# A change to a kernel

A Trainium2 kernel in raw Bass. Each change is traced through the code before it is run; then its result is given, and at the end why.

## The inputs

From the reference program:

~~~python
D_MODEL = 1024
BATCH = 1
SEQ = 512
DEPTH = 2
N_MIXERS = 2
N_CONV = (DEPTH + 1) // 2
N_ATTN = DEPTH // 2
CONV_WIDTH = 31
N_HEADS = 16
HEAD_DIM = D_MODEL // N_HEADS
BLOCK_Q = 128
PEER_HEADS = 8
PEER_DQ = 256
PEER_DQH = PEER_DQ // 2
N_KEYS = 128
N_EXPERTS = N_KEYS * N_KEYS
PEER_TOPK = 16
PEER_CHUNK = 128
ADA_CHUNKS = 6
EPS = 1e-6
kernel_name = 'hybrid_conv_stickbreak_peer_adaln'
_drawn_inputs = setup_inputs
def setup_inputs(seed: int = 0) -> dict:
    key = jax.random.key(seed)
    ks = jax.random.split(key, 24)
    D = D_MODEL
    n = jax.random.normal
    f = jnp.float32
    inv = D ** -0.5
    return {
        'x': n(ks[0], (BATCH, SEQ, D), f),
        'c': n(ks[1], (BATCH, D), f),
        'ada_w': n(ks[2], (DEPTH, D, ADA_CHUNKS * D), f) * (0.5 * inv),
        'ada_b': n(ks[3], (DEPTH, ADA_CHUNKS * D), f) * 0.01,
        'norm_mix_g': 1.0 + 0.02 * n(ks[4], (DEPTH, D), f),
        'norm_ffn_g': 1.0 + 0.02 * n(ks[5], (DEPTH, D), f),
        'cv_w_in': n(ks[6], (N_CONV, D, 2 * D), f) * inv,
        'cv_b_in': n(ks[7], (N_CONV, 2 * D), f) * 0.01,
        'cv_w_dw': n(ks[8], (N_CONV, CONV_WIDTH, D), f) * CONV_WIDTH ** -0.5,
        'cv_b_dw': n(ks[9], (N_CONV, D), f) * 0.01,
        'cv_ln_g': 1.0 + 0.02 * n(ks[10], (N_CONV, D), f),
        'cv_ln_b': n(ks[11], (N_CONV, D), f) * 0.01,
        'cv_w_out': n(ks[12], (N_CONV, D, D), f) * inv,
        'cv_b_out': n(ks[13], (N_CONV, D), f) * 0.01,
        'sb_w_qkv': n(ks[14], (N_ATTN, D, 3 * N_HEADS * HEAD_DIM), f) * inv,
        'sb_w_o': n(ks[15], (N_ATTN, N_HEADS * HEAD_DIM, D), f) * (N_HEADS * HEAD_DIM) ** -0.5,
        'pk_w_q': n(ks[16], (DEPTH, D, PEER_HEADS * PEER_DQ), f) * inv,
        'pk_keys': n(ks[17], (DEPTH, PEER_HEADS, 2, N_KEYS, PEER_DQH), f) * PEER_DQH ** -0.5,
        'pk_u': n(ks[18], (DEPTH, N_EXPERTS, D), f) * inv,
        'pk_v': n(ks[19], (DEPTH, N_EXPERTS, D), f),
        'final_g': 1.0 + 0.02 * n(ks[20], (D,), f),
    }
def setup_inputs(seed=0):
    import zlib
    import numpy as np
    out = dict(_drawn_inputs(seed))
    spreads = {}
    factors = {'norm_mix_g': 2.736,
     'cv_b_in': 4.221,
     'cv_b_dw': 3.205,
     'cv_ln_g': 2.922,
     'cv_ln_b': 4.126,
     'cv_b_out': 3.014,
     'final_g': 2.939}
    for name, (base, spread) in spreads.items():
        noise = np.random.default_rng([zlib.crc32(name.encode()), seed]).standard_normal(out[name].shape)
        drawn = base * np.exp(spread * noise) if base else spread * noise
        out[name] = __import__('jax').numpy.asarray(drawn.astype(out[name].dtype))
    for name, factor in factors.items():
        out[name] = (out[name] * factor).astype(out[name].dtype)
    return out
~~~

## The kernel

This version passes the check below. Parts that the changes do not touch are left out, as marked.

~~~python
from contextlib import ExitStack, contextmanager
import concourse.bass as bass
from concourse import mybir
F32 = mybir.dt.float32
I32 = mybir.dt.int32
U32 = mybir.dt.uint32
ALU = mybir.AluOpType
ACT = mybir.ActivationFunctionType
AX = mybir.AxisListType
P = 128
D = 1024
SEQ = 512
DEPTH = 2
KB = D // P
TILES = SEQ // P
HALF = 2 * P
WIDTH = 31
HEADS = 16
HD = D // HEADS
PAIRS = HEADS // 2
PH = 8
NK = 128
# ... lines 23 to 26 left out
NC = 256
CHUNK = KB * NC
# ... lines 29 to 33 left out
ROUND = NK // ROUNDS
GROUPS = ROUND
GROUP = HALF // GROUPS
# ... lines 37 to 40 left out
for _name, _n in (("c", KB), ("g_mix", DEPTH * KB), ("g_ffn", DEPTH * KB), ("b_in", 2 * KB), ("w_dw", KB * WIDTH),
# ... lines 42 to 45 left out
CHAIN = [("ada", 0, 0, 12), ("ada", 0, 1, 12),
         ("glu", 0, 0, 8), ("out", 0, 0, 4), ("pk", 0, 0, 8),
         ("ada", 1, 0, 12),
         ("glu", 0, 1, 8), ("out", 0, 1, 4), ("pk", 0, 1, 8),
         ("ada", 1, 1, 12),
# ... lines 51 to 57 left out
ADA_CHUNKS = 6 * D // NC
ADA_PART = ADA_CHUNKS // 2
SH1, SC1, G1, SH2, SC2, G2 = range(0, ADA_CHUNKS, D // NC)
class Steps:
    def __init__(self, engine, sem, met):
        self.engine, self.sem, self.met, self.count, self.static = engine, sem, met, 0, 0
    def apart(self):
        self.engine.sem_inc(self.met, 1)
    def __call__(self, instruction):
        instruction.then_inc(self.sem, 1)
        self.count = self.count + 1
        self.static += 1
        self.engine.wait_ge(self.sem, self.count)
    def behind(self, instruction):
        instruction.then_inc(self.sem, 1)
        self.engine.wait_ge(self.sem, self.count)
        self.count = self.count + 1
        self.static += 1
    def settle(self):
        self.engine.wait_ge(self.sem, self.count)
# ... lines 78 to 85 left out
def build(nc, a, out):
    with ExitStack() as ctx:
# ... lines 88 to 91 left out
        def sem(name):
            return ctx.enter_context(nc.semaphore(name))
        x = sb("x", [P, TILES, D])
        mod_rows = sb("mod_rows", [P, 3 * D])
        g1_row, sh2_row, sc2_row = (mod_rows[:, i * D:(i + 1) * D] for i in range(3))
        g2_row = sb("g2_row", [P, D])
        u_rows = sb("u_rows", [P, UR, D])
        v_rows = sb("v_rows", [P, VR, D])
        weights = sb("weights", [P, 2, CHUNK])
        h_rows = sb("h_rows", [P, 2, D])
        h_t = sb("h_t", [P, KB, HALF])
        scratch = sb("scratch", [P, 2 * D + 10 * NK])
        region = sb("region", [P, 2 * ROUND * HALF])
# ... lines 105 to 108 left out
        ada_rows = sb("ada_rows", [ADA_CHUNKS, NC])
        ada_bias = sb("ada_bias", [ADA_CHUNKS, NC])
# ... lines 111 to 137 left out
        gate_sum = sb("gate_sum", [P, PH])
        gate_inv = sb("gate_inv", [P, PH])
        xn = scratch[:, 0:D]
        qs = scratch[:, D:2 * D].rearrange("p (s n) -> p s n", s=2)
        rankings = [scratch[:, 2 * D:], mod_rows[:, D:D + 10 * NK]]
        list_ = [r[:, 0:2 * NK].rearrange("p (c n) -> p c n", c=2) for r in rankings]
# ... lines 144 to 149 stand in the diff
        y = mod_rows[:, 0:D]
        pick_t = mod_rows[:, D:D + 3 * HALF].rearrange("p (m t) -> p m t", m=3)
        e_act = mod_rows[:, 2 * D:2 * D + 2 * HALF].rearrange("p (s t) -> p s t", s=2)
        sub_keys = u_rows[:, 0:2 * PH * NK // D, :].rearrange("p r n -> p (r n)")
        keys_t = region[:, 0:4096].rearrange("p (k t) -> p k t", k=KB)
        values = region[:, 4096:8192].rearrange("p (t n) -> p t n", t=TILES)
        q_t = region[:, 8192:10240].rearrange("p (k t) -> p k t", k=KB)
        beta = region[:, 10240:12288].rearrange("p (e t n) -> p e t n", e=2, t=2)
        stay = region[:, 14336:16384].rearrange("p (e t n) -> p e t n", e=2, t=2)
        a_t = region[:, 12288:14336].rearrange("p (e j q) -> p e j q", e=2, q=HALF)
        scores = region[:, 12288:16384].rearrange("p (t n) -> p t n", t=2)
        PAST = WIDTH - 1
        u_t = region[:, 0:KB * (PAST + HALF)].rearrange("p (k t) -> p k t", k=KB)
        c_t = region[:, 2288:4336].rearrange("p (k t) -> p k t", k=KB)
        c_sq = region[:, 4336:6384].rearrange("p (k t) -> p k t", k=KB)
        gate_sig = region[:, 6384:6896].rearrange("p (s t) -> p s t", s=2)
        ln_rstd = region[:, 6896:7152]
# ... lines 167 to 180 stand in the diff
        cols_in, x_in, b_out_in, g_ffn_in, final_in, keys_in = map(
            sem, ("cols_in", "x_in", "b_out_in", "g_ffn_in", "final_in", "keys_in"))
        consts_ready = sem("consts_ready")
# ... lines 184 to 192 stand in the diff
            sem, ("sig_ready", "conv_ready", "mean_full", "centred", "squared", "var_full", "dev_ready", "normed", "silu_ready"))
        scores_full, scores_ready = map(sem, ("scores_full", "scores_ready"))
        best_ready, exp_ready, picks_ready = map(sem, ("best_ready", "exp_ready", "picks_ready"))
        z_full, sigs_ready, a_ready, a_t_full, a_t_ready, o_full, o_ready = map(
            sem, ("z_full", "sigs_ready", "a_ready", "a_t_full", "a_t_ready", "o_full", "o_ready"))
        idx_staged = sem("idx_staged")
        u_in = [sem(f"u_in{i}") for i in range(UR)]
        v_in = [sem(f"v_in{i}") for i in range(VR)]
        u_used, v_used = sem("u_used"), sem("v_used")
        dots_ready, gelu_ready, acts_ready, x_peer = map(sem, ("dots_ready", "gelu_ready", "acts_ready", "x_peer"))
        utab_in = [sem(f"utab_in{i}") for i in range(2)]
        vtab_in = [sem(f"vtab_in{i}") for i in range(2)]
        picks_t_full, picks_t_ready, hots_ready, gates_full, gates_ready = map(
            sem, ("picks_t_full", "picks_t_ready", "hots_ready", "gates_full", "gates_ready"))
        e_dots_full, e_gelu_ready, e_act_ready, vtab_used, e_out_full = map(
            sem, ("e_dots_full", "e_gelu_ready", "e_act_ready", "vtab_used", "e_out_full"))
        act_steps, dve_steps, pool_steps = sem("act_steps"), sem("dve_steps"), sem("pool_steps")
        pool_waits_met, dve_waits_met = sem("pool_waits_met"), sem("dve_waits_met")
        out_ready, stored = sem("out_ready"), sem("stored")
# ... lines 212 to 215 left out
        def half_no(l, h):
            return 2 * l + h
        def norm_no(l, h, which, tt):
            return (half_no(l, h) * 2 + which) * 2 + tt
        N_NORMS = 4 * 2 * DEPTH
        PK = {(l, h): half_no(l, h) * 8 for l in range(DEPTH) for h in range(2)}
# ... lines 222 to 230 stand in the diff
            src = {("ada", l, part): a[f"ada{l}"][part * ADA_PART:(part + 1) * ADA_PART] for l in range(DEPTH) for part in range(2)}
            for h in range(2):
                src |= {("glu", 0, h): a["w_in"], ("out", 0, h): a["w_out"], ("qkv", 1, h): a["w_qkv"],
                        ("out", 1, h): a["w_o"], ("pk", 0, h): a["pk0"], ("pk", 1, h): a["pk1"]}
            def tables(l, before):
                def block_in(i, s, first):
                    n = i + dense_no(l, 0)
                    sp.wait_ge(*((acc_full, before - 1 + s) if first else (e_dots_full, n - 1)))
                    sp.dma_start(weights[:, s, 0:D], a["u_t"][bass.ds(i + l * NK, 1), :, :].rearrange("a p n -> p (a n)")
# ... lines 240 to 242 left out
                    sp.dma_start(weights[:, s, D:2 * D], a["pk_v"][bass.ds((i + l * NK) * NK, NK), :]).then_inc(vtab_in[s], 16)
# ... lines 244 to 248 left out
            for at, (stage, l, h, count) in enumerate(CHAIN):
# ... lines 250 to 257 left out
                for s in range(2):
                    if before is None:
                        load(s, s, None, 0)
                    elif stage == "qkv" and h == 0:
# ... lines 262 to 268 left out
                if stage == "ada" and h == 0:
                    if l:
                        sp.wait_ge(ada_ready, l)
                    sp.dma_start(ada_bias[:, :], a["ada_b"][l, :].rearrange("(i n) -> i n", n=NC)).then_inc(bias_in, 16)
# ... lines 273 to 275 left out
                if (stage, h) == ("ada", 0) and l == 0 or (stage, h) == ("qkv", 0):
                    if l:
                        sp.wait_ge(e_act_ready, l * NK)
                    sp.dma_start(g_ffn_row, a["g_ffn"][l, :].partition_broadcast(P)).then_inc(g_ffn_in, 16)
# ... lines 280 to 282 left out
                if (stage, l, h) in (("ada", 1, 1), ("pk", 1, 1)):
                    tables(0 if stage == "ada" else 1, base + count)
            sp.wait_ge(e_act_ready, DEPTH * NK)
            sp.dma_start(final_row, a["final_g"].partition_broadcast(P)).then_inc(final_in, 16)
            for t in range(TILES):
                sp.wait_ge(out_ready, t + 1)
                sp.dma_start(out[t * P:(t + 1) * P, :], x[:, t, :]).then_inc(stored, 16)
            sp.wait_ge(stored, 16 * TILES)
        @block.gpsimd
        def _(pool):
# ... lines 293 to 304 left out
            steps(nc.gpsimd.memset(ones_mean[:, :], 1.0 / D))
# ... lines 306 to 309 left out
            pool.sem_inc(u_used, U_CREDIT)
            pool.sem_inc(v_used, V_CREDIT)
# ... lines 312 to 336 left out
            for q in range(2 * DEPTH):
# ... lines 338 to 349 left out
        def _(pe):
            pe.sem_inc(acc_free, CREDIT)
            pe.sem_inc(scores_ready, CREDIT)
            pe.sem_inc(gates_ready, CREDIT)
# ... lines 354 to 362 left out
            def by_token(lhs):
                def product(s, i):
                    for tt in range(2):
                        for k in range(KB):
                            last = nc.tensor.matmul(acc[s][:, tt * NC:(tt + 1) * NC], lhs(k, tt),
                                                    weights[:, s, k * NC:(k + 1) * NC], start=k == 0, stop=k == KB - 1)
                    return last
                return product
            def by_channel(s, i):
                for c in range(2):
                    for k in range(KB):
                        last = nc.tensor.matmul(acc[s][:, c * HALF:(c + 1) * HALF],
                                                weights[:, s, k * NC + c * P:k * NC + (c + 1) * P], h_t[:, k, :],
                                                start=k == 0, stop=k == KB - 1)
                return last
            def norm(l, h, which):
                for tt in range(2):
# ... lines 380 to 383 left out
                    for g in range(2):
                        for j in range(4):
                            k = 4 * g + j
                            last = nc.tensor.transpose(mid[g][:, j * P:(j + 1) * P], xn[:, k * P:(k + 1) * P], ident[:, :])
                        last.then_inc(xn_t_full, 1)
            def ada(l, part):
# ... lines 390 to 396 stand in the diff
                    window = ADA_CHUNKS - 1 - n
                    for k in range(KB):
                        last = nc.tensor.matmul(out_e[0][0:ADA_CHUNKS, 0:NC], c_pad[:, k, window:window + ADA_CHUNKS],
                                                weights[:, i % 2, k * NC:(k + 1) * NC], start=n + k == 0,
                                                stop=n == ADA_CHUNKS - 1 and k == KB - 1)
# ... lines 402 to 422 stand in the diff
                pe.wait_ge(h_t_ready, norm_no(0, h, 0, 1) + 1)
                chunks("glu", 0, h, by_channel)
                pe.wait_ge(conv_ready, h + 1)
                for k in range(KB):
                    last = nc.tensor.matmul(mid[0][:, 0:HALF], ones_mean[:, :], c_t[:, k, :], start=k == 0, stop=k == KB - 1)
                last.then_inc(mean_full, 1)
                pe.wait_ge(squared, h + 1)
                for k in range(KB):
                    last = nc.tensor.matmul(mid[1][:, 0:HALF], ones_mean[:, :], c_sq[:, k, :], start=k == 0, stop=k == KB - 1)
                last.then_inc(var_full, 1)
                pe.wait_ge(silu_ready, h + 1)
                chunks("out", 0, h, by_token(lambda k, tt: c_t[:, k, tt * P:(tt + 1) * P]))
            def attention(h):
# ... lines 436 to 439 left out
                        pe.wait_ge(weights_in[s], i * 16 + (base // 2 + 1) * 16)
                        pe.wait_ge(acc_free, i * 2 + (base + s + 1))
                        by_channel(s, i).then_inc(acc_full, 1)
                with pe.Fori(0, 2) as i:
                    for s in range(2):
                        base = BASE["qkv", 1, h] + 8
# ... lines 446 to 451 stand in the diff
                def logits(head, tt):
                    p, e = head // 2, head % 2
                    unit = (h * HEADS + head) * 2 + tt
                    if unit >= 4:
                        pe.wait_ge(sigs_ready, unit - 3)
                    nc.tensor.matmul(zed[e][tt][:, 0:keys_seen(tt)], q_t[e * HD:(e + 1) * HD, p, tt * P:(tt + 1) * P],
# ... lines 458 to 461 left out
                for head in range(HEADS):
# ... lines 463 to 466 left out
                    for tt in range(2):
# ... lines 468 to 471 left out
                        for j in range(keys_seen(tt) // P):
                            last = nc.tensor.transpose(acc[tt][:, j * P:(j + 1) * P], beta[:, e, tt, j * P:(j + 1) * P], ident[:, :])
                        last.then_inc(a_t_full, 1)
# ... lines 475 to 478 left out
                    for j in range(blocks):
                        q0 = 0 if j < blocks - 1 else P
                        last = nc.tensor.matmul(mid[e][:, q0:HALF], values[:, j, p * P:(p + 1) * P], a_t[:, e, j, q0:HALF],
                                                start=j == 0, stop=j == blocks - 1)
                    last.then_inc(o_full, 1)
                pe.wait_ge(o_ready, (h + 1) * HEADS)
                chunks("out", 1, h, by_token(lambda k, tt: q_t[:, k, tt * P:(tt + 1) * P]))
            def select(l, h):
# ... lines 487 to 489 left out
                def score(s, i):
# ... lines 491 to 493 left out
                    for tt in range(2):
                        for c in range(2):
                            at = tt * 2 * NK + c * NK
                            last = nc.tensor.matmul(mid[s][:, at:at + NK], qs[:, s, c * HALF + tt * P:c * HALF + (tt + 1) * P],
                                                    sub_keys[:, bass.ds(i * (2 * NK) + c * NK, NK)], start=True, stop=True)
                    last.then_inc(scores_full, 1)
# ... lines 500 to 507 left out
                    pe.wait_ge(weights_in[0], i * 16 + (base // 2 + 2) * 16)
                    pe.wait_ge(acc_free, i * 2 + (base + 3))
                    by_channel(0, i).then_inc(acc_full, 1)
                    score(1, i * 2 + 1)
                project(3, 1)
                score(0, 6)
# ... lines 514 to 519 stand in the diff
                        at = m * HALF + tt * P
                        last = nc.tensor.transpose(mid[at // 512][:, at % 512:at % 512 + P], src, ident[:, :])
                last.then_inc(picks_t_full, 1)
                pe.wait_ge(picks_t_ready, l + 1)
                pe.wait_ge(ada_taken, 2)
                for c in range(4):
                    nc.tensor.matmul(out_e[c][:, :], zero_row[0:1, :], zero_row[0:1, 0:1].to_broadcast([1, 512]), start=True, stop=False)
                def gates_group(i, s):
# ... lines 528 to 530 left out
                    for t in range(GROUP):
                        last = nc.tensor.matmul(mid[s][:, t * ROUND:(t + 1) * ROUND], hot2[:, s, t, :], hot1[:, s, t, :],
                                                start=True, stop=True)
                    last.then_inc(gates_full, 1)
                def u_block(pair, s):
# ... lines 536 to 539 left out
                    for k in range(KB):
                        last = nc.tensor.matmul(acc[s][:, 0:HALF], weights[:, s, k * P:(k + 1) * P], h_t[:, k, :],
                                                start=k == 0, stop=k == KB - 1)
                    last.then_inc(e_dots_full, 1)
                def v_block(pair, s):
                    pe.wait_ge(vtab_in[s], pair * 16 + (dense_no(l, 0) // 2 + 1) * 16)
                    pe.wait_ge(e_act_ready, pair * 2 + (dense_no(l, 0) + s + 1))
                    for tt in range(2):
                        for c in range(2):
                            last = nc.tensor.matmul(out_e[2 * tt + c][:, :], e_act[:, s, tt * P:(tt + 1) * P],
                                                    weights[:, s, D + c * 512:D + (c + 1) * 512], start=False, stop=False)
                    last.then_inc(vtab_used, 1)
# ... lines 552 to 564 left out
                u_block(NK // 2 - 1, 1)
                v_block(NK // 2 - 1, 0)
                v_block(NK // 2 - 1, 1)
                for c in range(4):
                    last = nc.tensor.matmul(out_e[c][:, :], zero_row[0:1, :], zero_row[0:1, 0:1].to_broadcast([1, 512]), start=False, stop=True)
                last.then_inc(e_out_full, 1)
# ... lines 571 to 580 stand in the diff
                    select(*at)
                elif what == "peer":
                    peer(at[0])
        @block.scalar
        def _(act):
            steps = Steps(act, act_steps, None)
            act.wait_ge(consts_ready, 1)
            act.wait_ge(cols_in, 16)
            nc.scalar.activation(c_act[:, :], col("c"), ACT.Silu).then_inc(c_silu_ready, 1)
            def roots(n, t, xn_free):
# ... lines 591 to 594 left out
                nc.scalar.activation(root[:, :], sumsq[:, :], ACT.Sqrt, scale=1.0 / D, bias=eps_col[:, :]).then_inc(root_ready, 1)
                act.wait_ge(rstd_ready, n + 1)
            def scaled(t):
                nc.scalar.activation(xn[:, :], x[:, t, :], ACT.Copy, scale=rstd[:, t % 2:t % 2 + 1]).then_inc(xn_ready, 1)
            def norm(l, h, which):
                if which:
                    act.wait_ge(acc_free, acc_done("out", l, h))
# ... lines 602 to 608 stand in the diff
                    rows_made = 2 * l + (tt * which if h == 0 else 2)
                    if tt == 0:
                        roots(n // 2, 2 * h, (h_rows_ready, rows_made) if rows_made else None)
                    elif rows_made:
                        act.wait_ge(h_rows_ready, rows_made)
                    scaled(2 * h + tt)
                    for g in range(2):
                        act.wait_ge(xn_t_full, 2 * n + g + 1)
                        for j in range(4):
                            k = 4 * g + j
                            last = nc.scalar.activation(h_t[:, k, tt * P:(tt + 1) * P], mid[g][:, j * P:(j + 1) * P], ACT.Identity,
                                                        scale=mod_cols[:, 2 * which + 1, k:k + 1],
                                                        bias=mod_cols[:, 2 * which, k:k + 1])
                    last.then_inc(h_t_ready, 1)
            def conv(h):
                base = BASE["glu", 0, h]
                with act.Fori(0, 4) as i:
                    for s in range(2):
                        act.wait_ge(acc_full, i * 2 + (base + s + 1))
                        nc.scalar.activation(gate_sig[:, s, :], acc[s][:, HALF:2 * HALF], ACT.Sigmoid,
# ... lines 629 to 632 left out
                nc.scalar.activation(ln_rstd, mid[1][:, 0:HALF], ACT.Sqrt, bias=eps_col[:, :]).then_inc(dev_ready, 1)
                act.wait_ge(normed, h + 1)
                for k in range(KB):
                    last = nc.scalar.activation(c_t[:, k, :], c_t[:, k, :], ACT.Silu, scale=col("ln_g", k), bias=col("ln_b", k))
                last.then_inc(silu_ready, 1)
            def attention(h):
                base = BASE["qkv", 1, h]
                for kind in range(3):
                    with act.Fori(0, 2) as i:
                        for s in range(2):
                            act.wait_ge(acc_full, i * 2 + (base + 4 * kind + s + 1))
                            two = acc[s][:, :].rearrange("p (c t) -> p c t", c=2)
                            if kind == 0:
                                to = q_t[:, bass.ds(i * 4 + 2 * s, 2), :]
                            elif kind == 1:
                                to = keys_t[:, bass.ds(i * 4 + 2 * s, 2), h * HALF:(h + 1) * HALF]
                            else:
                                to = values[:, 2 * h:2 * h + 2, bass.ds(i * (2 * NC) + s * NC, NC)]
                            nc.scalar.activation(to, two, ACT.Copy).then_inc(acc_free, 1)
                if h:
                    exps(1, 0)
                act.wait_ge(picks_ready, TILES + 2 * h)
                def sigmoids(head, e):
                    for tt in range(2):
                        n = (2 * h + tt + 1) * P
                        act.wait_ge(z_full, (head + h * HEADS) * 2 + (tt + 1))
                        for to, sign in ((stay, -1), (beta, 1)):
                            last = nc.scalar.activation(to[:, e, tt, 0:n], zed[e][tt][:, 0:n], ACT.Sigmoid, scale=sign * HD ** -0.5)
                        last.then_inc(sigs_ready, 1)
                def head_out(head, p, e, more):
                    if more:
                        sigmoids(head + 1, 1 - e)
                    for tt in range(2):
                        n = (2 * h + tt + 1) * P
                        act.wait_ge(a_t_full, (head + h * HEADS) * 2 + (tt + 1))
                        nc.scalar.activation(a_t[:, e, 0:n // P, tt * P:(tt + 1) * P],
                                             acc[tt][:, 0:n].rearrange("p (j q) -> p j q", q=P), ACT.Copy).then_inc(a_t_ready, 1)
                    act.wait_ge(o_full, head + (h * HEADS + 1))
                    nc.scalar.activation(q_t[e * HD:(e + 1) * HD, bass.ds(p, 1), :],
                                         mid[e][e * HD:(e + 1) * HD, 0:HALF].unsqueeze(1), ACT.Copy).then_inc(o_ready, 1)
# ... lines 673 to 678 left out
            def select(l, h):
# ... lines 680 to 682 left out
                def take_q(i, s):
                    act.wait_ge(acc_full, i + (base + 1))
                    nc.scalar.activation(qs[:, s, :], acc[s][:, :], ACT.Copy).then_inc(acc_free, 1)
                def take_scores(i, s):
                    act.wait_ge(scores_full, i + (PK[l, h] + 1))
                    nc.scalar.activation(scores[:, :, bass.ds(i * (2 * NK), 2 * NK)],
                                         mid[s][:, :].rearrange("p (t n) -> p t n", t=2), ACT.Copy).then_inc(scores_ready, 1)
# ... lines 690 to 707 left out
            def peer(l):
                act.wait_ge(picks_t_full, l + 1)
                nc.scalar.activation(pick_t[:, 0:2, :].rearrange("p m t -> p (m t)"), mid[0][:, :], ACT.Copy)
                nc.scalar.activation(pick_t[:, 2, :], mid[1][:, 0:HALF], ACT.Copy).then_inc(picks_t_ready, 1)
                def take_gates(g, i, s):
                    act.wait_ge(gates_full, i * 2 + ((l * ROUNDS + g) * GROUPS + s + 1))
                    nc.scalar.activation(gates_t[:, g % 2, :, bass.ds(i * (2 * GROUP) + s * GROUP, GROUP)],
                                         mid[s][:, 0:GROUP * ROUND].rearrange("p (t i) -> p i t", t=GROUP), ACT.Copy
# ... lines 716 to 720 left out
                for g in range(ROUNDS):
# ... lines 722 to 724 left out
                    def blocks(b):
                        for n in range(PER_BATCH):
                            act.wait_ge(e_dots_full, b * PER_BATCH + (dense_no(l, g) + n + 1))
                            nc.scalar.activation(e_act[:, n % 2, :], acc[n % 2][:, 0:HALF], ACT.Gelu).then_inc(e_gelu_ready, 1)
# ... lines 729 to 733 left out
                            row_gelu(q, b + 1)
                    else:
                        with act.Fori(0, BATCHES // 2 - 1) as b:
                            blocks(b)
                            row_gelu(q, b + (first + 1))
                        blocks(BATCHES // 2 - 1)
# ... lines 740 to 747 stand in the diff
                        act.wait_ge(out_ready, t)
                    scaled(t)
            def ada(l):
                act.wait_ge(acc_full, BASE["ada", l, 1] + ADA_PART)
                nc.scalar.activation(ada_rows[:, :], out_e[0][0:ADA_CHUNKS, 0:NC], ACT.Copy).then_inc(ada_taken, 1)
            for what, *at in ORDER:
                if what == "ada" and at[1]:
                    ada(at[0])
                elif what == "mix":
# ... lines 757 to 760 left out
                elif what == "sel":
# ... lines 762 to 765 left out
                elif what == "peer":
                    peer(at[0])
                elif what == "final":
                    final()
        @block.vector
        def _(dve):
            steps = Steps(dve, dve_steps, dve_waits_met)
            tt_op, ts_op = nc.vector.tensor_tensor, nc.vector.tensor_scalar
            stt_op = nc.vector.scalar_tensor_tensor
# ... lines 775 to 778 left out
                nc.vector.reciprocal(rstd[:, :], root[:, :]).then_inc(rstd_ready, 1)
            def ada(l):
                if l == 0:
                    dve.wait_ge(c_silu_ready, 1)
                    steps(nc.vector.memset(c_pad[:, :, :], 0.0))
                    nc.vector.tensor_copy(c_pad[:, :, ADA_CHUNKS - 1:ADA_CHUNKS], c_act[:, :].unsqueeze(2)).then_inc(c_pad_ready, 1)
# ... lines 785 to 791 stand in the diff
                    for r in range(2):
                        steps(nc.vector.tensor_copy(mod_cols[:, to + r, :].rearrange("p (k c) -> p k c", c=2), columns[:, m + r]))
                at = l * KB
                steps(stt_op(out=mod_cols[:, 1, :], in0=mod_cols[:, 1, :], scalar=1.0, in1=col("g_mix", at, KB),
# ... lines 796 to 811 stand in the diff
                    for tt in range(2):
                        n = norm_no(l, h, which, tt)
                        dve.wait_ge(xn_ready, n + 1)
                        steps(tt_op(h_rows[:, tt, :], xn[:, :], sc2_row, ALU.mult))
                        tt_op(h_rows[:, tt, :], h_rows[:, tt, :], sh2_row, ALU.add).then_inc(h_rows_ready, 1)
            def residual(l, h):
                base = BASE["out", l, h]
                with steps.loop(2, 2) as i:
                    for s in range(2):
                        dve.wait_ge(acc_full, i * 2 + (base + s + 1))
                        at = bass.ds(i * (2 * NC) + s * NC, NC)
                        both = y_tmp[:, :].rearrange("p (t n) -> p t n", t=2)
                        steps(tt_op(both, acc[s][:, :].rearrange("p (t n) -> p t n", t=2),
                                    g1_row[:, at].unsqueeze(1).to_broadcast([P, 2, NC]), ALU.mult))
                        to = x[:, 2 * h:2 * h + 2, at]
                        tt_op(to, to, both, ALU.add).then_inc(acc_free, 1)
                        dve.wait_ge(acc_free, i * 2 + (base + CREDIT + s + 1))
            def conv(h):
# ... lines 830 to 835 left out
                for tt in range(2):
                    steps(tt_op(x[:, 2 * h + tt, :], x[:, 2 * h + tt, :], b_out_row, ALU.add))
                base = BASE["glu", 0, h]
                with steps.loop(4, 2 * WIDTH) as i:
                    for s in range(2):
# ... lines 841 to 843 left out
                        stt_op(out=region[:, bass.ds(row, HALF)], in0=acc[s][:, 0:HALF], scalar=col("b_in", i * 2 + s),
                               in1=gate_sig[:, s, :], op0=ALU.add, op1=ALU.mult).then_inc(acc_free, 1)
                    dve.wait_ge(acc_free, i * 2 + (base + CREDIT + 2))
                    for j in range(WIDTH):
                        for s in range(2):
                            row = i * (2 * (PAST + HALF)) + s * (PAST + HALF)
                            to = region[:, bass.ds(i * (2 * HALF) + (2288 + s * HALF), HALF)]
                            seen = region[:, bass.ds(row + j, HALF)]
                            tap = col("w_dw", i * (2 * WIDTH) + (s * WIDTH + j))
                            if j == 0:
                                steps.behind(ts_op(to, seen, tap, col("b_dw", i * 2 + s), ALU.mult, ALU.add))
                            else:
                                steps.behind(stt_op(out=to, in0=seen, scalar=tap, in1=to, op0=ALU.mult, op1=ALU.add))
                steps.settle()
                dve.sem_inc(conv_ready, 1)
                dve.wait_ge(mean_full, h + 1)
                wide = [P, KB, HALF]
                tt_op(c_t, c_t, mid[0][:, 0:HALF].unsqueeze(1).to_broadcast(wide), ALU.subtract).then_inc(centred, 1)
                dve.wait_ge(dev_ready, h + 1)
                steps(nc.vector.reciprocal(ln_rstd, ln_rstd))
                tt_op(c_t, c_t, ln_rstd.unsqueeze(1).to_broadcast(wide), ALU.mult).then_inc(normed, 1)
                residual(0, h)
            def attention(h):
                def head_weights(head, e):
                    keys = [(2 * h + tt + 1) * P for tt in range(2)]
                    for tt, n in enumerate(keys):
                        dve.wait_ge(sigs_ready, head * 2 + (h * HEADS * 2 + tt + 1))
                        own = slice(n - P, n)
                        steps.behind(tt_op(stay[:, e, tt, own], stay[:, e, tt, own], not_past[:, :], ALU.max))
                        steps.behind(tt_op(beta[:, e, tt, own], beta[:, e, tt, own], keep_past[:, :], ALU.mult))
                    for tt, n in enumerate(keys):
                        steps.behind(nc.vector.tensor_tensor_scan(
                            out=stay[:, e, tt, 0:n][:, ::-1], data0=stay[:, e, tt, 0:n][:, ::-1], data1=stay[:, e, tt, 0:n][:, ::-1],
                            initial=1.0, op0=ALU.mult, op1=ALU.bypass))
                    for tt, n in enumerate(keys):
                        if tt:
                            steps.settle()
                        tt_op(beta[:, e, tt, 0:n - 1], beta[:, e, tt, 0:n - 1], stay[:, e, tt, 1:n], ALU.mult).then_inc(a_ready, 1)
# ... lines 882 to 885 left out
            def select(l, h):
# ... lines 887 to 889 left out
                def rank(head):
                    def both(step, *at):
                        for tt in range(2):
                            steps.behind(step(tt, *at))
                    def both_apart(step, *at):
                        for tt in range(2):
                            steps.apart()
                            steps.behind(step(tt, *at))
# ... lines 898 to 909 left out
                    both(lambda tt: tt_op(cand[tt][:, :].rearrange("p (i k) -> p i k", i=TOPK),
                                          top[:, tt, 0, :].unsqueeze(2).to_broadcast([P, TOPK, TOPK]),
                                          top[:, tt, 1, :].unsqueeze(1).to_broadcast([P, TOPK, TOPK]), ALU.add))
# ... lines 913 to 922 left out
                    both(lambda tt: tt_op(onehot[tt], place_f[:, tt, :, :].unsqueeze(3).to_broadcast(sixteens),
                                          iota16[:, :].unsqueeze(1).unsqueeze(1).to_broadcast(sixteens), ALU.is_equal))
                    both(lambda tt: tt_op(onehot[tt], onehot[tt], top_f[:, tt, :, :].unsqueeze(2).to_broadcast(sixteens),
                                          ALU.mult))
                    both(lambda tt: nc.vector.tensor_reduce(best_of[:, tt, :, :], onehot[tt], axis=AX.X, op=ALU.add))
                    here = bass.ds(head * TOPK, TOPK)
                    if h == 0:
                        both(lambda tt: ts_op(pre_idx[:, tt, :], best_of[:, tt, 0, :], float(NK), float(l * NK * NK),
                                              ALU.mult, ALU.add))
                        both(lambda tt: tt_op(pick_idx[:, tt, here], pre_idx[:, tt, :], best_of[:, tt, 1, :], ALU.add))
# ... lines 933 to 940 left out
                steps.settle()
                for tt in range(2):
                    j = 2 * half_no(l, h) + tt
                    gates = pick_gate[:, h, tt, :].rearrange("p (h k) -> p h k", h=PH)
                    tt_op(gates, best_all[:, tt, :, :], best_all[:, tt, :, 0:1].to_broadcast([P, PH, TOPK]), ALU.subtract
                          ).then_inc(best_ready, 1)
                    dve.wait_ge(exp_ready, j + 1)
                    steps(nc.vector.tensor_reduce(gate_sum[:, :], gates, axis=AX.X, op=ALU.add))
                    steps(nc.vector.reciprocal(gate_inv[:, :], gate_sum[:, :]))
                    tt_op(gates, gates, gate_inv[:, :].unsqueeze(2).to_broadcast([P, PH, TOPK]), ALU.mult
                          ).then_inc(picks_ready, 1)
            def u_dot(q, b, r):
                dve.wait_ge(u_in[r], (b + q * BATCHES) * 16 + 16)
                stt_op(out=u_rows[:, r, :], in0=u_rows[:, r, :], scalar=1.0, in1=h_rows[:, q % 2, :], op0=ALU.mult, op1=ALU.mult,
                       accum_out=dots[:, bass.ds(b * BATCH + r, 1)]).then_inc(u_used, 1)
            def dots_done(q, b):
                dve.wait_ge(u_used, (b + q * BATCHES) * BATCH + (BATCH + U_CREDIT))
                dve.sem_inc(dots_ready, 1)
            def weigh(q, b):
                dve.wait_ge(gelu_ready, b + (q * BATCHES + 1))
                at = bass.ds(b * BATCH, BATCH)
                tt_op(acts[:, at], acts[:, at], pick_gate[:, 0, q % 2, at], ALU.mult).then_inc(acts_ready, 1)
                dve.wait_ge(acts_ready, b + (q * BATCHES + 1))
            def v_add(q, b, r):
# ... lines 965 to 967 left out
                stt_op(out=y[:, :], in0=v_rows[:, r % VR, :], scalar=acts[:, bass.ds(b * BATCH + r, 1)], in1=y[:, :],
                       op0=ALU.mult, op1=ALU.add).then_inc(v_used, 1)
            def add_peer(source, t, c):
                half = slice(c * 512, (c + 1) * 512)
                steps(tt_op(y_tmp[:, :], source, g2_row[:, half], ALU.mult))
                steps(tt_op(x[:, t, half], x[:, t, half], y_tmp[:, :], ALU.add))
            def peer(l):
                dve.wait_ge(picks_t_ready, l + 1)
                def hots(g, i, s):
                    dve.wait_ge(gates_ready, i * 2 + ((l * ROUNDS + g) * GROUPS + s + 1))
                    for t in range(GROUP):
                        token = i * (2 * GROUP) + (s * GROUP + t)
                        ts_op(hot2[:, s, t, :], iota_keys[:, :], pick_t[:, 1, bass.ds(token, 1)],
                              pick_t[:, 2, bass.ds(token, 1)], ALU.is_equal, ALU.mult)
                    wide = [P, GROUP, ROUND]
                    steps(tt_op(hot1[:, s, :, :], iota_keys[:, g * ROUND:(g + 1) * ROUND].unsqueeze(1).to_broadcast(wide),
                                pick_t[:, 0, bass.ds(i * (2 * GROUP) + s * GROUP, GROUP)].unsqueeze(2).to_broadcast(wide),
                                ALU.is_equal))
                    dve.sem_inc(hots_ready, 1)
# ... lines 987 to 993 left out
                for g in range(ROUNDS):
# ... lines 995 to 998 left out
                    def four(b, after):
                        weigh(q, b + first)
                        for n in range(PER_BATCH):
                            dve.wait_ge(e_gelu_ready, b * PER_BATCH + (dense_no(l, g) + n + 1))
                            tt_op(e_act[:, n % 2, :], e_act[:, n % 2, :],
                                  region[:, bass.ds(b * (PER_BATCH * HALF) + (g % 2 * ROUND + n) * HALF, HALF)], ALU.mult
# ... lines 1005 to 1016 left out
                            four(b, (q, b + 1))
                    else:
                        with steps.loop(BATCHES // 2 - 1, per) as b:
                            four(b, (q, b + (first + 1)))
                        four(BATCHES // 2 - 1, (q + 1, 0) if q % 2 == 0 else None)
# ... lines 1022 to 1032 stand in the diff
                    if t % 2 == 0:
                        reciprocal_root((N_NORMS + t) // 2)
                    dve.wait_ge(xn_ready, N_NORMS + t + 1)
                    tt_op(x[:, t, :], xn[:, :], final_row, ALU.mult).then_inc(out_ready, 1)
# ... lines 1037 to 1047 stand in the diff
                    select(*at)
                elif what == "peer":
                    peer(at[0])
                elif what == "final":
                    final()
def kernel(**inputs):
# ... lines 1054 to 1057 left out
    def chunked(w):
        n = w.shape[1]
        return np.ascontiguousarray(w.reshape(KB, P, n // NC, NC).transpose(2, 1, 0, 3)).reshape(n // NC, P, CHUNK)
    def column(v):
        return v.reshape(-1, P).T
    w_in = a["cv_w_in"][0].reshape(D, 2, KB, P).transpose(0, 2, 1, 3).reshape(D, 2 * D)
    arrays = {
# ... lines 1065 to 1067 left out
        "pk_u": a["pk_u"].reshape(DEPTH * NK * NK, D), "pk_v": a["pk_v"].reshape(DEPTH * NK * NK, D),
# ... lines 1069 to 1073 left out
    arrays["u_t"] = a["pk_u"].reshape(DEPTH * NK, NK, KB, P).transpose(0, 3, 2, 1).reshape(DEPTH * NK, P, D)
    for l in range(DEPTH):
        arrays[f"ada{l}"] = chunked(a["ada_w"][l])
# ... lines 1077 to 1084 left out
    out = nc.dram_tensor("out", (SEQ, D), F32, kind="ExternalOutput").ap()
    build(nc, aps, out)
    got = run_bass_kernel_spmd(nc, [feeds], core_ids=[0])
    return got.results[0]["out"].reshape(1, SEQ, D)
~~~

## The check

Each version is built for the chip and then run in the instruction-level simulator with its race detector on. The run must end, and the outputs must be finite and agree with the reference within bounds. A version can fail by a data race, a semaphore race, a deadlock, NaN or inf, wrong values, a read of memory that it has not written, or a refusal by the build. The simulator fills memory that was never written with NaN and refuses most reads of bytes that still belong to an earlier tile. The race detector takes semaphore waits and drains, with what follows from them, as order. Queue order serves between TensorE's matmuls and transposes, except in the row-tile case below; on another engine it does not order a compute instruction's write after an earlier compute instruction's read, whatever the distance. It also counts as data races, when nothing orders them, two engines on one PSUM bank and 32-partition quadrant, reads included; two matmuls from different row tiles of one tiling mode into one bank and quadrant; and two Pool instructions in which different Q7 cores both read or both write the same 16 partitions, the cores being counted from each operand's start partition. A wait on an engine's compute instruction covers its earlier compute instructions. Most reads of SBUF or PSUM bytes last written under another tensor's name are refused, padding included.

## Change 1, to the kernel above

~~~diff
--- before.py
+++ after.py
@@ -144,6 +144,7 @@
         rest = [r[:, 2 * NK:4 * NK] for r in rankings]
         cand = [r[:, 4 * NK:6 * NK] for r in rankings]
         onehot = [r[:, 6 * NK:10 * NK].rearrange("p (c i k) -> p c i k", c=2, i=TOPK) for r in rankings]
+        y_tmps = scratch[:, 2 * D:3 * D].rearrange("p (c n) -> p c n", c=2)
         y_tmp = scratch[:, 2 * D + 512:3 * D]
         hot2 = scratch[:, 0:2 * GROUP * NK].rearrange("p (s t n) -> p s t n", s=2, t=GROUP)
         hot1 = scratch[:, 2 * GROUP * NK:2 * GROUP * (NK + ROUND)].rearrange("p (s t n) -> p s t n", s=2, t=GROUP)
@@ -167,14 +168,13 @@
         b_out_row = region[:, 7168:8192]
         sh1_row = region[:, 0:1024]
         sc1_row = region[:, 1024:2048]
-        g_ffn_row = region[:, 2048:3072]
+        g_ffn_row = region[:, 15360:16384]
         final_row = region[:, 0:1024]
         gates_t = region[:, :].rearrange("p (g i t) -> p g i t", g=2, t=HALF)
         out_e = [ps(f"out_e{i}") for i in range(4)]
         acc = [ps("acc0"), ps("acc1")]
         mid = [ps("mid0"), ps("mid1")]
         zed = [out_e[0:2], out_e[2:4]]
-        wide = out_e + acc + mid
         def col(name, i=None, n=1):
             at, size = COLS[name]
             return cols[:, at:at + size] if i is None else cols[:, bass.ds(i + at, n)]
@@ -184,9 +184,9 @@
         weights_in = [sem(f"weights_in{i}") for i in range(2)]
         bias_in = sem("bias_in")
         acc_full, acc_free = sem("acc_full"), sem("acc_free")
-        c_silu_ready, c_pad_ready, ada_full, ada_taken, ada_ready, cols_full, rows_full, mod_ready, rows_ready = map(
-            sem, ("c_silu_ready", "c_pad_ready", "ada_full", "ada_taken", "ada_ready", "cols_full", "rows_full", "mod_ready",
-                  "rows_ready"))
+        c_silu_ready, c_pad_ready, ada_taken, ada_ready, cols_full, rows_full, mod_ready, rows_ready, rows_done = map(
+            sem, ("c_silu_ready", "c_pad_ready", "ada_taken", "ada_ready", "cols_full", "rows_full", "mod_ready",
+                  "rows_ready", "rows_done"))
         root_ready, rstd_ready, xn_ready, xn_t_full, h_t_ready, h_rows_ready = map(
             sem, ("root_ready", "rstd_ready", "xn_ready", "xn_t_full", "h_t_ready", "h_rows_ready"))
         sig_ready, conv_ready, mean_full, centred, squared, var_full, dev_ready, normed, silu_ready = map(
@@ -222,9 +222,9 @@
         block = ctx.enter_context(nc.Block())
         def dense_no(l, g, i=0):
             return (l * ROUNDS + g) * ROUND + i
-        ORDER = [("ada", 0, 0), ("ada", 0, 1), ("spread", 0), ("mix", 0, 0), ("sel", 0, 0), ("ada", 1, 0), ("mix", 0, 1),
+        ORDER = [("ada", 0, 0), ("ada", 0, 1), ("mix", 0, 0), ("sel", 0, 0), ("ada", 1, 0), ("mix", 0, 1),
                  ("sel", 0, 1), ("ada", 1, 1), ("peer", 0),
-                 ("spread", 1), ("mix", 1, 0), ("sel", 1, 0), ("mix", 1, 1), ("sel", 1, 1), ("peer", 1), ("final",)]
+                 ("mix", 1, 0), ("sel", 1, 0), ("mix", 1, 1), ("sel", 1, 1), ("peer", 1), ("final",)]
         @block.sync
         def _(sp):
             sp.dma_start(cols[:, :], a["cols"]).then_inc(cols_in, 16)
@@ -390,7 +390,7 @@
                 pe.wait_ge(c_pad_ready, 1)
                 base = BASE["ada", l, part]
                 if l and part == 0:
-                    pe.wait_ge(ada_taken, l)
+                    pe.wait_ge(rows_ready, 8 * l)
                 for i in range(ADA_PART):
                     n = part * ADA_PART + i
                     pe.wait_ge(weights_in[i % 2], (base + i) // 2 * 16 + 16)
@@ -402,21 +402,22 @@
                     last.then_inc(acc_full, 1)
                 pe.wait_ge(acc_free, base + CREDIT)
                 pe.sem_inc(acc_free, ADA_PART)
-            def spread(l):
+            def spread_columns(l):
                 pe.wait_ge(ada_ready, l + 1)
-                if l:
-                    pe.wait_ge(x_peer, 4 * l)
                 for c in range(2):
                     last = nc.tensor.matmul(mid[0][:, c * ADA_CHUNKS:(c + 1) * ADA_CHUNKS], ada_rows[:, c * P:(c + 1) * P],
                                             ident[0:ADA_CHUNKS, 0:ADA_CHUNKS], start=True, stop=True)
                 last.then_inc(cols_full, 1)
+            def spread_rows(l):
+                if l:
+                    pe.wait_ge(x_peer, 4 * l)
                 for m, first in enumerate((G1, SH2, SC2, G2)):
                     for c in range(D // NC):
-                        to = wide[2 * m + c // 2][:, c % 2 * NC:(c % 2 + 1) * NC]
+                        if m >= 2 and c % 2 == 0:
+                            pe.wait_ge(rows_ready, 8 * l + 2 * (m - 2) + c // 2 + 1)
                         pick = ident[0:ADA_CHUNKS, first + c:first + c + 1].to_broadcast([ADA_CHUNKS, P])
-                        if m == 3 and c == 0:
-                            pe.wait_ge(mod_ready, l + 1)
-                        last = nc.tensor.matmul(to, pick, ada_rows[:, :], start=True, stop=True)
+                        last = nc.tensor.matmul(out_e[2 * (m % 2) + c // 2][:, c % 2 * NC:(c % 2 + 1) * NC], pick, ada_rows[:, :],
+                                                start=True, stop=True)
                         if c % 2:
                             last.then_inc(rows_full, 1)
             def conv(h):
@@ -446,6 +447,7 @@
                         pe.wait_ge(weights_in[s], i * 16 + (base // 2 + 1) * 16)
                         pe.wait_ge(acc_free, i * 2 + (base + s + 1))
                         by_token(lambda k, tt: h_t[:, k, tt * P:(tt + 1) * P])(s, i).then_inc(acc_full, 1)
+                pe.wait_ge(rows_done, DEPTH)
                 pe.wait_ge(acc_free, acc_done("qkv", 1, h))
                 def keys_seen(tt):
                     return (2 * h + tt + 1) * P
@@ -514,6 +516,7 @@
                 score(1, 7)
             def peer(l):
                 pe.wait_ge(picks_ready, 4 * (l + 1))
+                pe.wait_ge(mod_ready, 2)
                 for m in range(3):
                     for tt in range(2):
                         src = pick_key[:, tt, m, :] if m < 2 else pick_gate[:, 1, tt, :]
@@ -571,10 +574,12 @@
             for what, *at in ORDER:
                 if what == "ada":
                     ada(*at)
-                elif what == "spread":
-                    spread(at[0])
+                    if at[1]:
+                        spread_columns(at[0])
                 elif what == "mix":
                     norm(at[0], at[1], 0)
+                    if at[1] == 0:
+                        spread_rows(at[0])
                     conv(at[1]) if at[0] == 0 else attention(at[1])
                 elif what == "sel":
                     norm(at[0], at[1], 1)
@@ -602,7 +607,7 @@
                 elif l == 0:
                     act.wait_ge(x_in, 16)
                 else:
-                    act.wait_ge(x_peer, 4)
+                    act.wait_ge(x_peer, 2 + 2 * h)
                 act.wait_ge(mod_ready, l + 1)
                 for tt in range(2):
                     n = norm_no(l, h, which, tt)
@@ -740,8 +745,8 @@
                         if q % 2 == 0:
                             row_gelu(q + 1, 0)
             def final():
-                act.wait_ge(x_peer, 2 * TILES)
                 for t in range(TILES):
+                    act.wait_ge(x_peer, 2 * TILES - (2 if t < 2 else 0))
                     if t % 2 == 0:
                         roots((N_NORMS + t) // 2, t, (out_ready, t) if t else None)
                     else:
@@ -785,7 +790,7 @@
                 dve.wait_ge(ada_taken, l + 1)
                 dve.wait_ge(bias_in, 16 * (l + 1))
                 tt_op(ada_rows[:, :], ada_rows[:, :], ada_bias[:, :], ALU.add).then_inc(ada_ready, 1)
-            def spread(l):
+            def spread_columns(l):
                 dve.wait_ge(cols_full, l + 1)
                 columns = mid[0][:, 0:2 * ADA_CHUNKS].rearrange("p (c m k) -> p m k c", c=2, m=6)
                 for to, m in ((0, 0), (2, 3)):
@@ -796,16 +801,18 @@
                              op0=ALU.add, op1=ALU.mult))
                 stt_op(out=mod_cols[:, 3, :], in0=mod_cols[:, 3, :], scalar=1.0, in1=col("g_ffn", at, KB),
                        op0=ALU.add, op1=ALU.mult).then_inc(mod_ready, 1)
+            def spread_rows(l):
                 rows = [g1_row, sh2_row, sc2_row, g2_row]
                 for i in range(8):
                     dve.wait_ge(rows_full, 8 * l + i + 1)
-                    nc.vector.tensor_copy(rows[i // 2][:, i % 2 * 512:(i % 2 + 1) * 512], wide[i][:, :]).then_inc(rows_ready, 1)
+                    nc.vector.tensor_copy(rows[i // 2][:, i % 2 * 512:(i % 2 + 1) * 512], out_e[i % 4][:, :]).then_inc(rows_ready, 1)
                 dve.wait_ge(rows_ready, 8 * (l + 1))
                 if l == 0:
                     dve.wait_ge(b_out_in, 16)
                     steps(tt_op(b_out_row, b_out_row, g1_row, ALU.mult))
                 dve.wait_ge(g_ffn_in, 16 * (l + 1))
-                steps(stt_op(out=sc2_row, in0=sc2_row, scalar=1.0, in1=g_ffn_row, op0=ALU.add, op1=ALU.mult))
+                stt_op(out=sc2_row, in0=sc2_row, scalar=1.0, in1=g_ffn_row, op0=ALU.add, op1=ALU.mult).then_inc(rows_done, 1)
+                dve.wait_ge(rows_done, l + 1)
             def norm(l, h, which):
                 reciprocal_root(norm_no(l, h, which, 0) // 2)
                 if which and h == 0:
@@ -1022,11 +1029,16 @@
                         dve.wait_ge(v_used, (q + 1) * PICKS + V_CREDIT)
                         for c in range(2):
                             add_peer(y[:, c * 512:(c + 1) * 512], q % 2, c)
+                dve.sem_inc(x_peer, 2)
                 dve.wait_ge(e_out_full, l + 1)
                 for tt in range(2):
                     for c in range(2):
-                        add_peer(out_e[2 * tt + c][:, :], 2 + tt, c)
-                dve.sem_inc(x_peer, 4)
+                        steps.behind(tt_op(y_tmps[:, c, :], out_e[2 * tt + c][:, :], g2_row[:, c * 512:(c + 1) * 512], ALU.mult))
+                    for c in range(2):
+                        half = slice(c * 512, (c + 1) * 512)
+                        steps.behind(tt_op(x[:, 2 + tt, half], x[:, 2 + tt, half], y_tmps[:, c, :], ALU.add))
+                steps.settle()
+                dve.sem_inc(x_peer, 2)
             def final():
                 dve.wait_ge(final_in, 16)
                 for t in range(TILES):
@@ -1037,11 +1049,11 @@
             for what, *at in ORDER:
                 if what == "ada" and at[1]:
                     ada(at[0])
-                elif what == "spread":
-                    spread(at[0])
+                    spread_columns(at[0])
                 elif what == "mix":
                     if at[1] == 0:
                         norm(at[0], 0, 0)
+                        spread_rows(at[0])
                     conv(at[1]) if at[0] == 0 else attention(at[1])
                 elif what == "sel":
                     norm(at[0], at[1], 1)
~~~

### Trace

1. Hunks, in order.
- `y_tmps` is added: scratch[2048:3072] as two 512 columns. The old `y_tmp` is its second half.
- `g_ffn_row` moves to region[15360:16384], and `wide` goes.
- `ada_full` is dropped and `rows_done` added.
- ORDER loses "spread".
- PE `ada` waits `rows_ready` 8l. `spread` splits into columns (mid[0]) and rows (out_e only).
- PE attention waits `rows_done` 2. PE `peer` waits `mod_ready` 2.
- PE dispatch: columns after ada part 1, rows after the first norm.
- ACT waits on `x_peer` become 2+2h, and 6 or 8 in `final`.
- DVE has the same split. The end of `peer` uses `y_tmps` and `behind`, with two increments of 2.

2. Sizes. The region is 2*ROUND*HALF = 16384, since `scores` ends there and `gates_t` fills it. So ROUND = 32, ROUNDS = 4, GROUP = 8. hot2 is scratch[0:2048], hot1 is scratch[2048:2560], and xn is scratch[0:1024]. No buffer grows. The printed code uses neither `wide` at build level nor `ada_full` any more; the `wide` lists in DVE are local.

3. Could the rows in out_e collide with their copies? For l=0, m=0 writes out_e[0], out_e[1] and m=1 writes out_e[2], out_e[3]. m=2, c=0 waits `rows_ready` 1 before out_e[0]; c=2 waits 2 before out_e[1]. m=3 waits 3 and 4 for out_e[2] and out_e[3]. DVE copy i reads `out_e[i % 4]` after `rows_full` i+1 and raises `rows_ready` to i+1. Each bank is thus rewritten only after its copy. For l=1 the values are 9 to 12. Two `start=True` matmuls share a bank in disjoint columns; per the Trainium skill's PSUM page, `start` clears written bits and not data, and nothing accumulates here. Banks and counts agree.

4. Is out_e free before the rows? For l=0, out_e[0] held the ada sums, and ACT read them before `ada_taken`. DVE waits that before `ada_ready`, which PE waits in `spread_columns`. For l=1 PE waits `x_peer` 4, which DVE raises after `steps.settle()` over all out_e reads.

5. Layer 1's ada sums sit in out_e[0] from ("ada",1,0) to ("ada",1,1). PE enters after `rows_ready` 8, so all layer 0 copies are read. In between, conv and select write acc and mid; the zed logits come only in layer 1. The later peer seed waits `ada_taken` 2.

6. mid[0] at `spread_columns(1)`. Earlier readers are ACT's `take_scores` of sel(0,1). PE waits `ada_ready` 2, which follows ACT's `ada_taken` 2, later on ACT than those reads. DVE then reads from the 48 columns until `mod_ready` 2. PE's next write to mid[0] is the peer transposes, behind `pe.wait_ge(mod_ready, 2)`. For l=0 the next write is the norm's transposes of xn. ACT makes xn after `mod_ready` 1; PE's own wait on xn is in left-out lines of `norm`, where data flow needs it and the diff changes nothing.

7. Does the early `spread_columns(1)` overwrite mod_cols that ACT still reads? ACT's last layer 0 read is in norm(0,1,1), ahead of its ada(1) copy. DVE has waited `ada_taken` 2. The write comes after.

8. `x_peer` 2 now lets ACT start norm(1,0,0) while DVE finishes tiles 2 and 3. ACT reads x tiles 0 and 1. Both were stored by `add_peer`, whose `steps` waits for each instruction, before `dve.sem_inc(x_peer, 2)`. DVE meanwhile writes x tiles 2 and 3 only.
xn lies over hot2. ACT itself waited `gates_full` for the last group in `take_gates`, so PE's reads of hot2 are over, and DVE's writes came before those.
Body lines 591 to 594 of `roots` are left out, so its discarded output cannot be placed from the print; the printed user of these bytes is xn.

9. h_t in that early norm: PE read it in the u_blocks of peer(0). ACT writes it after `xn_t_full`, raised by later PE transposes. acc likewise: PE's first qkv write follows ACT's norm, itself behind ACT's gelu reads. The transposes go to mid, while DVE is on out_e, so no bank is shared.

10. Could ACT's early attention writes touch live gates? q_t at 8192:10240 and keys_t at 0:4096 lie over gates_t, which DVE reads in `four`. Those reads precede the `add_peer` steps of the last round, and `x_peer` 2 follows them. The same holds for values.

11. `g_ffn_row` at 15360:16384 is gates_t with g=1, i=28 to 31, the very last blocks. Sync waits `e_act_ready` 128 before the layer 1 DMA. That count belongs to the multiply that reads i=31 (its increment target is on a left-out line, but PE waits it per block), so the bytes are dead. DVE reads the row after `g_ffn_in` 32. Its next writer is ACT into `stay` (14336:16384), after `z_full`; PE issues logits after `rows_done` 2, which is raised on the DVE instruction that reads the row. In layer 0 scores come only after residual, later on DVE. Moving off 2048:3072 also removes an overlap with keys_t, which ACT may now write during `spread_rows(1)`.

12. mod_rows at `spread_rows(1)`. sc2_row lies over e_act, read by PE's v_blocks; DVE waited `e_out_full`. sh2_row lies over pick_t, whose DVE reads precede waited steps. g1_row lies over y, read by waited `add_peer` steps. g2_row's reads end at `settle`. The copies are waited for at `rows_ready` 16 before use.

13. `y_tmps` with `behind`: each call issues, then waits for all earlier ones. Call them A (y0), B (y1), C (x from y0), D (x from y1), then E to H for tt=1. Before C, the wait after B gives A. Before D, the wait after C gives B. E rewrites y0: the wait after D gives C. F rewrites y1: the wait after E gives D. G and H have E and F. `settle` gives H before the second increment. y0 overlaps hot1, whose PE reads ended before `e_out_full`. Each multiply has one PSUM input, which VectorE allows.

14. Semaphore totals: peer(0) gives x_peer 2 then 4, and peer(1) 6 then 8. ACT waits 2 (h=0), 4 (h=1), 6 (t<2), 8 (t≥2). All are reached, and only DVE increments. In `final`, DVE writes x tile 0 only after finishing its peer code.

15. Cycles: in mix(0,0) ACT runs roots after `mod_ready` 1; DVE answers with `rstd_ready` before `spread_rows`. PE's norm needs ACT only, then PE and DVE trade rows. DVE's `g_ffn_in` and `b_out_in` come from Sync loads; layer 1's needs `e_act_ready` 128, already met in peer(0). PE's `rows_done` wait follows its own row matmuls. No cycle forms. ada_rows is rewritten by ACT(1) only after `acc_full` from PE instructions later than `spread_rows(0)`.

16. Weighing. No fault was found. The riskiest new access is ACT's early xn and q_t writing after `x_peer` 2, closed by the waited `add_peer` steps before `dve.sem_inc(x_peer, 2)` and by ACT's own `gates_full` waits. The residual doubt lies in left-out lines, `roots` above all. The forecast is that this version passes.

Verdict before the run: it passes the check (chance of passing: 85 in 100).

### Result

The version passed the check.

## Why change 1 passed

A near version failed with a data race:

~~~text
RaceCondition: Single-core race (core 0)
WRITE(region) without proper synchronization with prior op READ(region) which is DVE instruction #3290, but this WRITE is only synchronized with DVE instructions through #3289.
Prior Instruction I-13101 : DVE TensorScalarPtr wait:S[g_ffn_in]>=32 out=[dt.float32@mod_rows_set+2048:[[3072, 128], [1, 1024]]] in=[dt.float32@mod_rows_set+2048:[[3072, 128], [1, 1024]], 1, dt.float32@region_set+15360:[[16384, 128], [1, 1024]]] op0=AluOpType.add reverse0=False op1=AluOpType.mult reverse1=False apply_transpose=False is_tensor_scalar_addr=False is_scalar_tensor_tensor=True is_tensor_tensor_scan=False negate_second_output=False  update:S[dve_steps]++1
[cut]
~~~

From that version to this one:

~~~diff
--- before.py
+++ after.py
@@ -185,7 +185,7 @@
         bias_in = sem("bias_in")
         acc_full, acc_free = sem("acc_full"), sem("acc_free")
-        c_silu_ready, c_pad_ready, ada_full, ada_taken, ada_ready, cols_full, rows_full, mod_ready, rows_ready = map(
-            sem, ("c_silu_ready", "c_pad_ready", "ada_full", "ada_taken", "ada_ready", "cols_full", "rows_full", "mod_ready",
-                  "rows_ready"))
+        c_silu_ready, c_pad_ready, ada_taken, ada_ready, cols_full, rows_full, mod_ready, rows_ready, rows_done = map(
+            sem, ("c_silu_ready", "c_pad_ready", "ada_taken", "ada_ready", "cols_full", "rows_full", "mod_ready",
+                  "rows_ready", "rows_done"))
         root_ready, rstd_ready, xn_ready, xn_t_full, h_t_ready, h_rows_ready = map(
             sem, ("root_ready", "rstd_ready", "xn_ready", "xn_t_full", "h_t_ready", "h_rows_ready"))
@@ -448,5 +448,5 @@
                         pe.wait_ge(acc_free, i * 2 + (base + s + 1))
                         by_token(lambda k, tt: h_t[:, k, tt * P:(tt + 1) * P])(s, i).then_inc(acc_full, 1)
-                pe.wait_ge(rows_ready, 8 * DEPTH)
+                pe.wait_ge(rows_done, DEPTH)
                 pe.wait_ge(acc_free, acc_done("qkv", 1, h))
                 def keys_seen(tt):
@@ -812,5 +812,6 @@
                     steps(tt_op(b_out_row, b_out_row, g1_row, ALU.mult))
                 dve.wait_ge(g_ffn_in, 16 * (l + 1))
-                steps(stt_op(out=sc2_row, in0=sc2_row, scalar=1.0, in1=g_ffn_row, op0=ALU.add, op1=ALU.mult))
+                stt_op(out=sc2_row, in0=sc2_row, scalar=1.0, in1=g_ffn_row, op0=ALU.add, op1=ALU.mult).then_inc(rows_done, 1)
+                dve.wait_ge(rows_done, l + 1)
             def norm(l, h, which):
                 reciprocal_root(norm_no(l, h, which, 0) // 2)
~~~

The easiest place to break is `g_ffn_row`, moved to `region[:, 15360:16384]`. Those bytes also lie inside `stay = region[:, 14336:16384]`, which ACT's `sigmoids` writes in layer 1. ACT does so after `act.wait_ge(z_full, ...)`, behind PE's logits, and PE issues those only after `pe.wait_ge(rows_done, DEPTH)`. `rows_done` is incremented by the very `stt_op` that reads `g_ffn_row`, so its second increment proves that read complete. The chain DVE read, `rows_done`, PE logits, `z_full`, ACT write is closed.

The near version had `pe.wait_ge(rows_ready, 8 * DEPTH)` instead. The last `rows_ready` increment comes from a `tensor_copy` that DVE issues before the `stt_op`; the `stt_op` updated only `dve_steps`, which that wait does not cover. The message shows just this: the prior op reads `region_set+15360` with 1024 columns, waits `g_ffn_in` at 32 (layer 1) and updates `dve_steps`, while the write is ordered with DVE only through #3289, one short of #3290. The writer is cut from the message; likely it is ACT's Sigmoid into `stay`. The deciding rule is the check's own: order comes from semaphore waits and drains, with what follows from them, and a wait on an engine's compute instruction covers its earlier compute instructions, not a later one.

The trace in hindsight. Step 11 decided it: it names the overlap with `stay` and closes it by "PE issues logits after `rows_done` 2, which is raised on the DVE instruction that reads the row". The near run confirms that edge is needed. 

Recounted: `region` is 2*32*256 = 16384 columns; `x_peer` reaches 2, 4, 6, 8; `rows_ready` reaches 16.

Steps 6 (PE's xn wait), 8 (`roots` body) and 11 (increment target of the multiply) rested on left-out lines. The pass settles those doubts for the checker only; behaviour on a chip was not run.

To carry over. When a row is moved onto bytes that another engine later overwrites, check that the semaphore guarding the overwrite is raised by the last instruction reading the row, by a later compute instruction of that engine, or behind a wait or drain that covers the read, not by an earlier one on the same engine.
